# A change to a kernel

A Trainium2 kernel in Tile for eight cores. Each change is traced through the code before it is run; then its result is given, and at the end why.

## The inputs

From the reference program:

~~~python
D_MODEL = 1024
BATCH = 1
SEQ = 512
DEPTH = 2
GRID_W = 64
CTX_LEN = 256
HEAD_DIM = 64
A_HEADS = D_MODEL // 128
A_KV_HEADS = A_HEADS // 4
A_GROUP = A_HEADS // A_KV_HEADS
B_HEADS = D_MODEL // 256
B_VDIM = 2 * HEAD_DIM
A_WIDTH = A_HEADS * HEAD_DIM
B_WIDTH = B_HEADS * B_VDIM
D_MIX = A_WIDTH + B_WIDTH
A_Q = A_HEADS * HEAD_DIM
A_KV = A_KV_HEADS * HEAD_DIM
B_QK = B_HEADS * 2 * HEAD_DIM
B_V = B_HEADS * B_VDIM
COL_SIZES = (A_Q, A_KV, A_KV, B_QK, B_QK, B_V)
D_IN = sum(COL_SIZES)
D_FF = ((8 * D_MODEL // 3 + 127) // 128) * 128
CONV_W = 3
Q_BLOCK = 128
ROPE_THETA = 10000.0
EPS = 1e-6
kernel_name = "hybrid_gqa_diffattn_convffn_dit"
_drawn_inputs = setup_float32
def setup_float32(seed: int = 0) -> dict:
    key = jax.random.key(0)
    ks = jax.random.split(key, 24)
    f32 = jnp.float32
    nrm = lambda k, shape, s: jax.random.normal(k, shape, f32) * s
    return {
        "x": nrm(ks[0], (BATCH, SEQ, D_MODEL), 1.0),
        "c": nrm(ks[1], (BATCH, D_MODEL), 1.0),
        "ctx": nrm(ks[2], (BATCH, CTX_LEN, D_MODEL), 1.0),
        "c_ctx": nrm(ks[3], (D_MODEL,), 1.0),
        "w_ada": nrm(ks[4], (DEPTH, D_MODEL, 6 * D_MODEL), 0.3 * D_MODEL ** -0.5),
        "b_ada": nrm(ks[5], (DEPTH, 6 * D_MODEL), 0.02),
        "g_attn": 1.0 + nrm(ks[6], (DEPTH, D_MODEL), 0.02),
        "w_in": nrm(ks[7], (DEPTH, D_MODEL, D_IN), D_MODEL ** -0.5),
        "g_qa": 1.0 + nrm(ks[8], (DEPTH, HEAD_DIM), 0.02),
        "g_ka": 1.0 + nrm(ks[9], (DEPTH, HEAD_DIM), 0.02),
        "lam_q1": nrm(ks[10], (DEPTH, HEAD_DIM), 0.1),
        "lam_k1": nrm(ks[11], (DEPTH, HEAD_DIM), 0.1),
        "lam_q2": nrm(ks[12], (DEPTH, HEAD_DIM), 0.1),
        "lam_k2": nrm(ks[13], (DEPTH, HEAD_DIM), 0.1),
        "g_sub": 1.0 + nrm(ks[14], (DEPTH, B_VDIM), 0.02),
        "w_o": nrm(ks[15], (DEPTH, D_MIX, D_MODEL), D_MIX ** -0.5),
        "g_ffn": 1.0 + nrm(ks[16], (DEPTH, D_MODEL), 0.02),
        "w_up": nrm(ks[17], (DEPTH, D_MODEL, 2 * D_FF), D_MODEL ** -0.5),
        "conv_w": nrm(ks[18], (DEPTH, CONV_W, 2 * D_FF), CONV_W ** -0.5),
        "conv_b": nrm(ks[19], (DEPTH, 2 * D_FF), 0.02),
        "w_down": nrm(ks[20], (DEPTH, D_FF, D_MODEL), D_FF ** -0.5),
        "g_final": 1.0 + nrm(ks[21], (D_MODEL,), 0.02),
    }
def setup_float32(seed=0):
    import zlib
    import numpy as np
    out = dict(_drawn_inputs(seed))
    spreads = {}
    factors = {'g_attn': 8.0,
     'g_qa': 8.0,
     'g_ka': 8.0,
     'lam_q1': 8.0,
     'lam_k1': 8.0,
     'lam_q2': 4.483,
     'lam_k2': 3.747,
     'g_sub': 8.0,
     'g_ffn': 8.0,
     'conv_b': 8.0,
     'g_final': 2.742}
    for name, (base, spread) in spreads.items():
        noise = np.random.default_rng([zlib.crc32(name.encode()), seed]).standard_normal(out[name].shape)
        drawn = base * np.exp(spread * noise) if base else spread * noise
        out[name] = __import__('jax').numpy.asarray(drawn.astype(out[name].dtype))
    for name, factor in factors.items():
        out[name] = (out[name] * factor).astype(out[name].dtype)
    return out
def setup_inputs():
    return {k: jnp.asarray(v).astype(jnp.bfloat16) for k, v in setup_float32(0).items()}
~~~

## The kernel

This version passes the check below. Parts that the changes do not touch are left out, as marked.

~~~python
import math
import numpy as np
import ml_dtypes
from concourse import mybir
import concourse.bass as bass
BF = mybir.dt.bfloat16
F32 = mybir.dt.float32
HF = mybir.dt.float16
YS = 1.0 / 16
AF = mybir.ActivationFunctionType
ALU = mybir.AluOpType
AX = mybir.AxisListType
G = [list(range(8))]
EPS = 1e-6
D = 1024
NL, NCX = 512, 256
FF = 2816
FS = 352
CT = [(0, 128), (128, 128), (256, 96)]
def input_shard_spec():
    return {}
def _tables():
    ident = np.eye(128, dtype=np.float32)
# ... lines 24 to 33 left out
    rt = np.zeros((128, 128), np.float32)
# ... lines 35 to 43 left out
    col = np.tile(np.arange(64, dtype=np.float32), rows)
# ... lines 45 to 48 left out
    cs = np.stack([np.concatenate([cos, cos], 0), np.concatenate([sin, sin], 0)], 1)
    cs = np.stack([cs, cs * 0.125], 1)
    b = ml_dtypes.bfloat16
    return cb.astype(b), cs.astype(np.float16)
def kernel(tc, ins, outs):
    nc = tc.nc
    out = outs[0]
    V, S, P = nc.vector, nc.scalar, nc.gpsimd
    strict, prev = [False], [None]
    class PE:
        def _do(self, f, a, k):
            i = f(*a, **k)
            if strict[0] and prev[0] is not None:
                tc.add_manual_dep(i.ins, prev[0].ins.name, mybir.DependencyInfo(
                    mybir.DependencyClass.NoSync, mybir.DependencyReason.DATA), reason="order")
            prev[0] = i
            return i
        def matmul(self, *a, **k):
            return self._do(nc.tensor.matmul, a, k)
        def transpose(self, *a, **k):
            return self._do(nc.tensor.transpose, a, k)
    T = PE()
    cbn, csn = _tables()
    cb_d = nc.inline_tensor(cbn, name="cbtab")
    cs_d = nc.inline_tensor(csn, name="cstab")
    pid = nc.sync.partition_id()
    hd = pid // 2
    half = pid & 1
    kvh = pid // 4
    pid_pe = nc.tensor.partition_id()
# ... lines 79 to 83 left out
    with es:
        pool = es.enter_context(tc.sbuf_pool(name="sbuf", bufs=1))
        wk = es.enter_context(tc.sbuf_pool(name="wk", bufs=2))
        pp = es.enter_context(tc.psum_pool(name="ps", bufs=1))
        def sb(name, shape, dt=BF):
            return pool.tile(shape, dt, name=name)
        def tmp(tag, shape, dt=BF, bufs=2):
            n = int(np.prod(shape[1:]))
            tg, full, nb = tag, shape, bufs
            if tag not in ("y", "ss", "pT", "aT", "dg", "dgb", "sm", "nm", "b0", "b8", "bv", "lk", "rl", "nr", "nrc", "nw"):
                if dt == F32:
                    tg, nb, w = "f", 6, 512
                elif n > 512:
                    tg, nb, w = "k", 4, 768
                else:
                    tg, nb, w = "h", 6, 512
                t = wk.tile([128, w], dt, name=tag, tag=tg, bufs=nb)
                v = t[0:shape[0], 0:n]
                if len(shape) == 3:
                    v = v.rearrange("p (a b) -> p a b", a=shape[1])
                return v
            if tag in ("lk", "bv"):
                nb = 1
            return wk.tile(shape, dt, name=tag, tag=tag, bufs=nb)
        bank = pp.tile([128, 8, 512], F32, name="bank")
        nxt = [0, None]
        pinned = set()
        def psum(shape, dt, nb):
            b = nxt[0]
            while b + nb > 8 or any(x in pinned for x in range(b, b + nb)):
                b = 0 if b + nb >= 8 else b + 1
            nxt[0] = (b + nb) % 8
            nxt[1] = set(range(b, b + nb))
            v = bank[0:shape[0], b:b + nb, :].rearrange("p b f -> p (b f)")
            if dt != F32:
                v = v.bitcast(dt)
# ... lines 120 to 122 left out
            return v
        def ps(shape=(128, 512), dt=F32):
            return psum(shape, dt, 1)
        def psb(shape, dt=F32):
            return psum(shape, dt, 2)
        e0 = sb("e0", [128, 8, 4], F32)
# ... lines 129 to 149 left out
        trig = [None]
        def pool_op(i):
            if trig[0] is not None:
                after(i, trig[0], sync=False)
            return i
        def ld(o, i, eng=None):
            return (eng or nc.sync).dma_start(out=o, in_=i)
        def after(x, y, sync=True):
            tc.add_manual_dep(x.ins, y.ins.name, mybir.DependencyInfo(
                mybir.DependencyClass.Sync if sync else mybir.DependencyClass.NoSync, mybir.DependencyReason.DATA), reason="order")
# ... lines 160 to 174 left out
        late = []
        def ldx(t):
            return ld(xt[:, t, :], ins["x"][0, t * 128:(t + 1) * 128, :] if t < 4 else ins["ctx"][0, (t - 4) * 128:(t - 3) * 128, :])
# ... lines 178 to 181 left out
        for t in range(3, 6):
            late.append(ldx(t))
        late.append(ld(rowq[0:2, :].rearrange("p (j d) -> p j d", j=2), ins["g_qa"][:, :].unsqueeze(1).broadcast_to([2, 2, 64])))
        late.append(ld(rowq[2:4, :].rearrange("p (j d) -> p j d", j=2), ins["g_ka"][:, :].unsqueeze(1).broadcast_to([2, 2, 64])))
        win = [dict() for _ in range(2)]
        wtile = {n: sb("w" + n, [128, 8, 192 if n == "v" else 128]) for n in ("ak", "bk", "aq", "bq", "v")}
        def load_win(l):
            d = []
            for nm, off, w in (("bk", 1280 + hd * 128, 128), ("bq", 768 + hd * 128, 128),
                               ("ak", 512 + kvh * 64, 64), ("aq", hd * 128, 128), ("av", 640 + kvh * 64, 64), ("bv", 1792 + hd * 128, 128)):
                if nm == "ak":
                    t = wtile[nm]
                    dst = t[:, :, 0:64]
                elif nm in ("av", "bv"):
                    t = win[l]["v"] = wtile["v"]
                    dst = t[:, :, 0:64] if nm == "av" else t[:, :, 64:192]
                else:
                    t = wtile[nm]
                    dst = t[:]
                win[l][nm] = t
                d.append(ld(dst, ins["w_in"][l, :, bass.ds(off, w)].rearrange("(k p) f -> p k f", p=128)))
                if nm == "ak" and l == 0:
                    pool_op(P.tensor_copy(t[:, :, 64:128], t[:, :, 0:64]))
                elif nm == "ak":
                    d.append(ld(t[:, :, 64:128], ins["w_in"][l, :, bass.ds(off, w)].rearrange("(k p) f -> p k f", p=128)))
            return d
        w0 = load_win(0)
        late += w0[:2]
        cs = sb("cs", [128, 2, 512], HF)
        late.append(ld(cs[:], cs_d[:, 0, :, :]))
        csq = sb("csq", [128, 2, 256], HF)
        late.append(ld(csq[:], cs_d[:, 1, :, bass.ds(half * 256, 256)]))
        late += w0[2:]
        late.append(ld(rowf[0:16, :], ins["g_ffn"][:, :].rearrange("l (k p) -> (l k) p", p=128)))
        late.append(ld(rowf[16:18, :], ins["g_sub"][:, :]))
        wa1t = sb("wa1", [128, 4096])
        wa1 = wa1t[:].rearrange("p (k f) -> p k f", k=8)
        wa2 = wa2t[:].rearrange("p (k f) -> p k f", k=8)
        lamv = sb("lamv", [128, 4, 2, 64])
        for i, n in enumerate(["lam_q1", "lam_k1", "lam_q2", "lam_k2"]):
            late.append(ld(lamv[:, i], ins[n][:, :].flatten().partition_broadcast(128)))
        late.append(ld(wa1, ins["w_ada"][0, :, bass.ds(pid * 512 + 2048, 512)].rearrange("(k p) f -> p k f", p=128)))
        xo = sb("xo", [128, 6, 128])
        late.append(ld(xo[:, 0:4, :], ins["x"][0, :, bass.ds(pid * 128, 128)].rearrange("(t p) f -> p t f", p=128)))
        late.append(ld(xo[:, 4:6, :], ins["ctx"][0, :, bass.ds(pid * 128, 128)].rearrange("(t p) f -> p t f", p=128)))
        crow = sb("crow", [16, 352])
        for l in range(2):
            for gv in range(2):
                b0i = (l * 2 + gv) * 4
                late.append(ld(crow[b0i:b0i + 3, :], ins["conv_w"][l, :, bass.ds(pid * FS + gv * FF, FS)]))
                late.append(ld(crow[b0i + 3:b0i + 4, :], ins["conv_b"][l:l + 1, bass.ds(pid * FS + gv * FF, FS)]))
        wo, wu, wd = [], [], []
        for l in range(2):
# ... lines 235 to 241 left out
        def load_o(l):
            return [ld(wo[l][:], ins["w_o"][l, :, bass.ds(pid * 128, 128)].rearrange("(k p) f -> p k f", p=128))]
        def load_u(l):
            return [ld(wu[l][:, k2 * 4:k2 * 4 + 4, gv, :],
                       ins["w_up"][l, k2 * 512:(k2 + 1) * 512, bass.ds(pid * FS + gv * FF, FS)].rearrange("(k p) f -> p k f", p=128))
                    for gv in range(2) for k2 in range(2)]
        def load_d(l):
            return [ld(wd[l][0:w, i, :], ins["w_down"][l, bass.ds(pid * FS + o, w), :]) for i, (o, w) in enumerate(CT)]
        late += load_o(0) + load_u(0) + load_d(0)
        gfin = sb("gfin", [64, 512])
        ident, blk, rt = cb[:, 0:128], cb[:, 128:256], cb[:, 256:384]
# ... lines 253 to 255 left out
        identh = sb("identh", [128, 128], HF)
# ... lines 257 to 270 left out
        after(act_last, first_tbl, sync=False)
        silv = sil[:].rearrange("p (t k) -> p t k", t=2)
        def nl_tables(behind):
            i = nc.scalar.preload_act_table_set("natural_log_exp_and_others")
            after(i, behind, sync=False)
        nl_tables(act_last)
        def silu_tables(behind):
            i = nc.scalar.preload_act_table_set("silu_and_others")
            after(i, behind, sync=False)
        def warm(n):
            p_ = ps()
            for _ in range(n):
                T.matmul(p_[:], ident, cb[:, 0:512], start=True, stop=True)
        def bcast(dst, src, **kw):
            s = sems.pop(0)
            dst, src = (x if isinstance(x, bass.AP) else x[:] for x in (dst, src))
            n = cc.remote_dma_broadcast_einops(dst, src, remote_sem=s, **kw)
            cc.wait_inc(s, n, acquire=[dst])
            trig[0] = cc.last_trigger
        def ag(dst, src):
            n = len((src if isinstance(src, bass.AP) else src[:]).shape)
            ax = " ".join("abcd"[:n - 1])
            return bcast(dst, src, repeat=f"R p {ax} -> S p R {ax}")
        def ada(w, nj, dst, nm):
            p = ps([128, nj * 2])
            for j in range(nj):
                for k in range(8):
                    T.matmul(p[:, j * 2:j * 2 + 2], w[:, k, j * 128:(j + 1) * 128], silv[:, :, k], start=(k == 0), stop=(k == 7))
            s = sb(nm, [128, nj * 2], F32)
            ev = V.tensor_copy(s[:], p[:])
            ag(dst, s)
            return ev
# ... lines 303 to 313 left out
        mod = sb("mod", [128, 96, 2], F32)
        def mod_in(buf, lo, n):
            V.tensor_tensor(mod[:, lo:lo + n, :], buf[:].rearrange("p r (j t) -> p (r j) t", t=2),
                            bT[:, lo:lo + n].unsqueeze(2).broadcast_to([128, n, 2]), ALU.add)
# ... lines 318 to 320 left out
        shb = [[None, None], [None, None]]
        def mk_sh(l, v, nm):
            t = sb(nm, [128, 8, 2], HF)
            V.tensor_copy(t[:], mod[:, l * 48 + v * 8:l * 48 + v * 8 + 8, :])
            return t
# ... lines 326 to 343 left out
        for nh in range(2):
            ld(gfin[nh * 32:nh * 32 + 32, :], ins["g_final"][nh * 512:nh * 512 + 512].partition_broadcast(32))
        pts = [psb([128, 2, 1024], HF) for _ in range(3)]
        def x_tr(p_, c, t):
            T.transpose(p_[:, c % 2, t * 128:(t + 1) * 128], xnt[t // 2][:, t % 2, c * 128:(c + 1) * 128], identh[:])
        def x_ev(p_, c):
            if c % 8 in (1, 4, 7):
                S.activation(hl0[:, c, :], p_[:, c % 2, 0:512], AF.Identity, scale=gsc0[:, c, 0:1])
                S.activation(hc0[:, c, :], p_[:, c % 2, 512:768], AF.Identity, scale=gsc0[:, c, 1:2])
            else:
                V.tensor_scalar(hl0[:, c, :], p_[:, c % 2, 0:512], gsc0[:, c, 0:1], None, ALU.mult)
                V.tensor_scalar(hc0[:, c, :], p_[:, c % 2, 512:768], gsc0[:, c, 1:2], None, ALU.mult)
# ... lines 356 to 358 left out
        for c in range(6):
            x_ev(pts[c // 2], c)
        pts.append(psb([128, 2, 1024], HF))
        for t in range(6):
            for c in (6, 7):
                x_tr(pts[3], c, t)
        for c in (6, 7):
            x_ev(pts[3], c)
        pr = ps([128, 4], BF)
        T.transpose(pr[:], rowq[:], ident[0:4, 0:4])
        colq = sb("colq", [128, 4], F32)
        V.tensor_copy(colq[:], pr[:])
        gq8 = sb("gq8", [128, 2], F32)
        V.tensor_scalar(gq8[:], colq[:, 0:2], 0.125, None, ALU.mult)
        rtq, rtk, cosq, cosk = [], [], [], []
        def rope_tabs(l):
            gq, gk = colq[:, l:l + 1], colq[:, 2 + l:3 + l]
            a, b_, c_, d_ = sb(f"rtq{l}", [128, 128]), sb(f"rtk{l}", [128, 128]), sb(f"cq{l}", [128, 256], HF), sb(f"ck{l}", [128, 512], HF)
            pool_op(P.tensor_scalar(b_[:], rt, gk, None, ALU.mult))
            pool_op(P.tensor_scalar(d_[:], cs[:, 0], gk, None, ALU.mult))
            pool_op(P.tensor_scalar(a[:], rt, gq, None, ALU.mult))
            pool_op(P.tensor_scalar(c_[:], csq[:, 0], gq, None, ALU.mult))
            rtq.append(a), rtk.append(b_), cosq.append(c_), cosk.append(d_)
        rope_tabs(0)
        kTt = {a: sb("kT" + a, [128, 768], HF) for a in "ab"}
        qTt = {a: sb("qT" + a, [128, 384], HF) for a in "ab"}
        alt = sb("al", [128, 2, 256], HF)
        act = sb("act", [128, 3, 768])
        sdl = xbig[:, 0:4, :].rearrange("p a (b f) -> p (a b) f", b=2)
        sdc = xbig[:, 4:6, :].rearrange("p a (b f) -> p (a b) f", b=4)
        vAB = sb("vAB", [128, 6, 192], HF)
        def qkv_pre(l):
            W = win[l]
            sh = shb[l][0]
            names = ["ak", "bk", "aq", "bq"]
            pb0 = ps([128, 8])
            for i in (1, 3, 0, 2):
                n = names[i]
                for k in range(8):
                    T.matmul(pb0[:, i * 2:i * 2 + 2], W[n][:, k, :], sh[:, k, :], start=(k == 0), stop=(k == 7))
            b0 = tmp("b0", [128, 4, 2], F32)
            V.tensor_copy(b0[:].rearrange("p a t -> p (a t)"), pb0[:])
            b8 = tmp("b8", [128, 2], F32)
            V.tensor_scalar(b8[:], b0[:, 3, :], 0.125, None, ALU.mult)
            return b0, b8
        def qkv(l, hl, hc, hook=None, pre=None):
            last = l == 1
            W = win[l]
            sh = shb[l][0]
            b0, b8 = pre if pre else qkv_pre(l)
            pks, kbs, pins = {}, {}, {}
            pmr = []
            def norms(sq, n, nm):
                pm = psb([128, 768])
                for lo in range(0, n, 512):
                    hi = min(n, lo + 512)
                    T.matmul(pm[:, lo:hi], blk, sq[:, lo:hi], start=True, stop=True)
                lk = tmp(nm, [128, n], F32)
                S.activation(lk[:, 0:n], pm[:, 0:n], AF.Ln, bias=eps_ap)
                S.activation(lk[:, 0:n], lk[:, 0:n], AF.Exp, scale=-0.5)
                return lk
            def rope(a):
                i = 0 if a == "a" else 1
                pk, kb = pks[a], kbs[a]
                prots = [ps([128, 512]), ps([128, 256])]
                pinned.difference_update(pins[a])
                for (lo, n, bi, R, co, si, dst) in (
                        (0, 512, i, rtk[l][:] if a == "a" else rt, cosk[l][:] if a == "a" else cs[:, 0], cs[:, 1], kTt[a]),
                        (512, 256, i + 2, rtq[l][:] if a == "a" else rt, cosq[l][:] if a == "a" else csq[:, 0], csq[:, 1], qTt[a])):
                    prot = prots.pop(0)
                    T.matmul(prot[:], R, kb[:, lo:lo + n], start=True, stop=True)
                    t1 = tmp("t1", [128, 512], F32)
                    t2 = tmp("t2", [128, 512], F32)
                    V.scalar_tensor_tensor(t1[:, 0:n], pk[:, lo:lo + n], b0[:, bi, 0:1], co, ALU.add, ALU.mult)
                    V.tensor_tensor(t2[:, 0:n], prot[:], si, ALU.mult)
                    if a == "a":
                        V.tensor_tensor(t1[:, 0:n], t1[:, 0:n], t2[:, 0:n], ALU.add)
                        V.tensor_tensor(dst[:, 0:n], t1[:, 0:n], pmr[0][:, lo:lo + n], ALU.mult)
                    else:
                        V.tensor_tensor(dst[:, 0:n], t1[:, 0:n], t2[:, 0:n], ALU.add)
            for a in "ba":
                i = 0 if a == "a" else 1
                if a == "a" and last:
                    hook("mid")
                pk = pks[a] = psb([128, 768])
                pins[a] = nxt[1]
                pinned.update(nxt[1])
                for k in range(8):
                    T.matmul(pk[:, 0:512], W[a + "k"][:, k, :], hl[:, k, :], start=(k == 0), stop=(k == 7))
                if a == "a":
                    rope("b")
                    if last:
                        hook("mid2")
                for k in range(8):
                    T.matmul(pk[:, 512:768], W[a + "q"][:, k, :], hl[:, k, bass.ds(half_pe * 256, 256)], start=(k == 0), stop=(k == 7))
                kb = kbs[a] = tmp("kb", [128, 768], HF)
                S.activation(kb[:, 0:512], pk[:, 0:512], AF.Identity, bias=b0[:, i, 0:1])
                S.activation(kb[:, 512:768], pk[:, 512:768], AF.Identity, bias=b0[:, i + 2, 0:1])
                if a == "a":
                    sq = tmp("sqk", [128, 768])
                    S.activation(sq[:, 0:512], pk[:, 0:512], AF.Square, bias=b0[:, 0, 0:1])
                    S.activation(sq[:, 512:768], pk[:, 512:768], AF.Square, bias=b0[:, 2, 0:1])
            m = 256 if last else 384
            def ctx_part(a):
                i = 0 if a == "a" else 1
                pc = ps([128, 384])
                for k in range(8):
                    T.matmul(pc[:, 0:256], W[a + "k"][:, k, :], hc[:, k, :], start=(k == 0), stop=(k == 7))
                if not last:
                    for k in range(8):
                        T.matmul(pc[:, 256:384], W[a + "q"][:, k, :], hc[:, k, bass.ds(half_pe * 128, 128)], start=(k == 0), stop=(k == 7))
                if a == "b":
                    S.activation(kTt[a][:, 512:768], pc[:, 0:256], AF.Identity, bias=b0[:, 1, 1:2])
                    if not last:
                        S.activation(qTt[a][:, 256:384], pc[:, 256:384], AF.Identity, bias=b8[:, 1:2], scale=0.125)
                else:
                    cb_ = tmp("kcb", [128, 384], HF)
                    sc_ = tmp("sqc", [128, 384])
                    S.activation(sc_[:, 0:256], pc[:, 0:256], AF.Square, bias=b0[:, 0, 1:2])
                    V.tensor_scalar(cb_[:, 0:256], pc[:, 0:256], b0[:, 0, 1:2], colq[:, 2 + l:3 + l], ALU.add, ALU.mult)
                    if not last:
                        S.activation(sc_[:, 256:384], pc[:, 256:384], AF.Square, bias=b0[:, 2, 1:2])
                        V.tensor_scalar(cb_[:, 256:384], pc[:, 256:384], b0[:, 2, 1:2], gq8[:, l:l + 1], ALU.add, ALU.mult)
                    lc = norms(sc_, m, "lq")
                    V.tensor_tensor(kTt[a][:, 512:768], cb_[:, 0:256], lc[:, 0:256], ALU.mult)
                    if not last:
                        V.tensor_tensor(qTt[a][:, 256:384], cb_[:, 256:384], lc[:, 256:384], ALU.mult)
            def vbias():
                bv = tmp("bv", [128, 2, 192], F32)
                pbv = ps([128, 2, 192])
                for t in range(2):
                    for k in range(8):
                        T.matmul(pbv[:, t, :], sh[:, k, t:t + 1].broadcast_to([128, 128]), W["v"][:, k, :], start=(k == 0), stop=(k == 7))
                V.tensor_copy(bv[:], pbv[:])
                return bv
            def values(ts):
                for t in ts:
                    pv = ps([128, 2, 192])
                    for j in range(2):
                        tt = t + j
                        for k in range(8):
                            lhs = hl[:, k, tt * 128:(tt + 1) * 128] if tt < 4 else hc[:, k, (tt - 4) * 128:(tt - 3) * 128]
                            T.matmul(pv[:, j, :], lhs, W["v"][:, k, :], start=(k == 0), stop=(k == 7))
                    V.tensor_tensor(vAB[:, t:t + 2, :], pv[:], bvt[0][:, 0 if t < 4 else 1, :].unsqueeze(1).broadcast_to([128, 2, 192]), ALU.add)
            bvt = []
            pmr.append(norms(sq, 768, "lk"))
            if last:
                bvt.append(vbias())
                values([0])
                hook("ctx")
                rope("a")
                values([2])
                strict[0] = False
                ctx_part("b")
            else:
                ctx_part("b")
                rope("a")
            ctx_part("a")
            hb = attend_S(l, "b", 0, 2, 0, None, [0])
            if hook:
                hook(0)
            hb = attend_S(l, "b", 0, 2, 0, hb, [1])
            if not last:
                bvt.append(vbias())
                values([0])
            aTb = attend_T(l, "b", hb, [0], 0)
            ha = attend_S(l, "a", 0, 2, 0, None, [0])
            if not last:
                values([2])
            attend_T(l, "b", hb, [1], 0, aTb)
            ha = attend_S(l, "a", 0, 2, 0, ha, [1])
            values([4])
            aTa = attend_T(l, "a", ha, [0], 0)
            if hook:
                hook(1)
            attend_P(l, "b", aTb, 2, 0, alt)
            attend_T(l, "a", ha, [1], 0, aTa)
            attend_P(l, "a", aTa, 2, 0, alt)
            ag(ra_l[l], alt)
        force = []
        last_exp = [None]
        def attend_S(l, a, q0, nqt, k0, st=None, qts=None):
            kn = 768 - k0
            if st is None:
                st = {}, {}, tmp("sm", [128, 4], F32, 4), tmp("nm", [128, 4], F32, 4)
            pt, dg, sm, nm = st
            for qt in (range(nqt) if qts is None else qts):
                pss = [psb([128, kn]) for _ in range(2)]
                for lo in range(0, kn, 512):
                    hi = min(kn, lo + 512)
                    for j in range(2):
                        r = slice(j * 64, j * 64 + 64)
                        mm = T.matmul(pss[j][:, lo:hi], qTt[a][r, q0 + qt * 128:q0 + (qt + 1) * 128], kTt[a][r, k0 + lo:k0 + hi], start=True, stop=True)
                        if force:
                            after(mm, force.pop(), sync=False)
                for j in range(2):
                    x = qt * 2 + j
                    V.reduce_max(nm[:, x:x + 1], pss[j][:], axis=AX.X, negate=True)
                    pt[j, qt] = tmp("pT", [128, 768], HF, 8)
                    last_exp[0] = S.activation(pt[j, qt][:, 0:kn], pss[j][:], AF.Exp, bias=nm[:, x:x + 1], accum_out=sm[:, x:x + 1])
                V.reciprocal(sm[:, qt * 2:qt * 2 + 2], sm[:, qt * 2:qt * 2 + 2])
                for j in range(2):
                    x = qt * 2 + j
                    if a == "b" and j == 1:
                        dg[j, qt] = tmp("dgb", [128, 128], BF, 2)
                        (P if nqt == 2 else V).tensor_scalar(dg[j, qt][:], ident, sm[:, x:x + 1], nlam[:, l:l + 1], ALU.mult, ALU.mult)
                    else:
                        dg[j, qt] = tmp("dg", [128, 128], HF, 6)
                        (V if a == "a" or nqt == 1 else P).tensor_scalar(dg[j, qt][:], ident, sm[:, x:x + 1], None, ALU.mult)
            return st
        def attend_O(l, a, ptdg, q0, nqt, k0, dst):
            attend_P(l, a, attend_T(l, a, ptdg, range(nqt), k0), nqt, k0, dst)
        def attend_T(l, a, ptdg, qts, k0, aT=None):
            pt, dg = ptdg[0:2]
            nk = 6 - k0 // 128
            if aT is None:
                aT = {j: tmp("aT", [128, 6, 256], HF if a == "a" else BF, 3) for j in range(2 if a == "a" else 1)}
            for qt in qts:
                for j in aT:
                    p_ = psb([128, nk, 128])
                    for i in range(nk):
                        c = i * 128
                        if a == "a":
                            T.matmul(p_[:, i, :], pt[j, qt][:, c:c + 128], dg[j, qt][:], start=True, stop=True)
                        else:
                            T.matmul(p_[:, i, :], pt[0, qt][:, c:c + 128], dg[0, qt][:], start=True, stop=False)
                            T.matmul(p_[:, i, :], pt[1, qt][:, c:c + 128], dg[1, qt][:], start=False, stop=True)
                    o_ = aT[j][:, 0:nk, qt * 128:(qt + 1) * 128]
                    if j == 1:
                        V.tensor_copy(o_, p_[:])
                    else:
                        S.activation(o_, p_[:], AF.Copy)
            return aT
        def attend_P(l, a, aT, nqt, k0, dst):
            qn = nqt * 128
            kts = list(range(k0 // 128, 6))
            nk = len(kts)
            if a == "a":
                po = ps([128, qn])
                for j in range(2):
                    for i, kt in enumerate(kts):
                        T.matmul(po[j * 64:(j + 1) * 64, :], vAB[:, kt, 0:64], aT[j][:, i, 0:qn], start=(i == 0), stop=(i == nk - 1))
                S.activation(dst[:, 0, :], po[:], AF.Copy)
            else:
                po = ps([128, qn])
                for i, kt in enumerate(kts):
                    T.matmul(po[:], vAB[:, kt, 64:192], aT[0][:, i, 0:qn], start=(i == 0), stop=(i == nk - 1))
                sq = tmp("sqd", [128, 256])
                S.activation(sq[:, 0:qn], po[:], AF.Square)
                pm = ps([128, qn])
                T.matmul(pm[:], o128[:], sq[:, 0:qn], start=True, stop=True)
                rs = tmp("rsd", [128, 256], F32)
                S.activation(rs[:, 0:qn], pm[:], AF.Ln, bias=eps_ap)
                last_exp[0] = S.activation(rs[:, 0:qn], rs[:, 0:qn], AF.Exp, scale=-0.5)
                V.scalar_tensor_tensor(dst[:, 1, :], po[:], gsub[:, l:l + 1], rs[:, 0:qn], ALU.mult, ALU.mult)
        def wo_proj(l, buf, o, n, t):
            p_ = ps([128, n])
            for c in range(8):
                h, ab = c % 4, c // 4
                mw = T.matmul(p_[:], wo[l][:, c, :], buf[:, 2 * h:2 * h + 2, ab, :], start=(c == 0), stop=(c == 7))
            V.scalar_tensor_tensor(xres[:, o:o + n], p_[:], own[l][:, 2, t:t + 1], xres[:, o:o + n], ALU.mult, ALU.add)
            return mw
        def send_y(o, n, scale, hdst, sdst, nm):
            sq = tmp("sqy", [128, 512])
            S.activation(sq[:, 0:n], xres[:, o:o + n], AF.Square)
            y = tmp("y", [128, n], HF)
            V.tensor_scalar(y[:], xres[:, o:o + n], scale, None, ALU.mult)
            return lambda: send_b(n, sq, y, hdst, sdst)
        def send_b(n, sq, y, hdst, sdst):
            m = n // 128
            p_ = ps([128, m])
            for t in range(m):
                T.matmul(p_[:, t:t + 1], sq[:, t * 128:(t + 1) * 128], ones[:, 0:1], start=True, stop=True)
            s_ = tmp("ss", [128, m], F32)
            V.tensor_copy(s_[:], p_[:])
            ag(sdst, s_)
            ag(hdst, y)
        I32 = mybir.dt.int32
        def rsqrt_ms(o, ss, p, m):
            x, y, a = (tmp("nw", [128, 4], F32, 6) for _ in range(3))
            x, y, a = x[0:p, 0:m], y[0:p, 0:m], a[0:p, 0:m]
            V.tensor_scalar(x, ss, 1.0 / D, EPS, ALU.mult, ALU.add)
            V.tensor_scalar(y.bitcast(I32), x.bitcast(I32), 1, None, ALU.logical_shift_right)
            V.tensor_scalar(y.bitcast(I32), y.bitcast(I32), -1, 0x5F3759DF, ALU.mult, ALU.add)
            for it in range(3):
                V.tensor_tensor(a, y, y, ALU.mult)
                V.scalar_tensor_tensor(a, a, -0.5, x, ALU.mult, ALU.mult)
                V.scalar_tensor_tensor(o if it == 2 else y, a, 1.5, y, ALU.add, ALU.mult)
        def norm_in(hb, st, n, newton=False, behind=()):
            m = n // 128
            r_ = tmp("nr", [128, 4], F32)
            f_ = V.tensor_reduce(r_[:, 0:m], st[:].rearrange("p r t -> p t r"), axis=AX.X, op=ALU.add)
            rc_ = tmp("nrc", [128, 4], HF)
            if newton:
                rs_ = tmp("nr", [128, 4], F32)
                rsqrt_ms(rs_[:, 0:m], r_[:, 0:m], 128, m)
                V.tensor_scalar(rc_[:, 0:m], rs_[:, 0:m], 1.0 / YS, None, ALU.mult)
            else:
                S.activation(r_[:, 0:m], r_[:, 0:m], AF.Ln, scale=1.0 / D, bias=eps_ap)
                S.activation(rc_[:, 0:m], r_[:, 0:m], AF.Exp, scale=-0.5, bias=epst[:, 1:2])
            p_ = ps([128, n])
            for t in range(m):
                mm = T.matmul(p_[:, t * 128:(t + 1) * 128], rc_[:, t:t + 1].broadcast_to([128, 128]), identh[:], start=True, stop=True)
                if t == 0 and behind:
                    after(mm, behind[0], sync=False)
                    if len(behind) > 1:
                        after(f_, behind[1], sync=False)
            rb_ = tmp("nrb", [128, 512], HF)
            last_exp[0] = S.activation(rb_[:, 0:n], p_[:], AF.Copy)
            for k in range(8):
                i_ = V.tensor_tensor(hb[:, k, :], hb[:, k, :], rb_[:, 0:n], ALU.mult)
            return i_
        def ffn_bias(l):
# ... lines 672 to 682 left out
            return lambda: ffn_bias_b(l, pb0, bf, fx, pin_)
        def ffn_bias_b(l, pb0, bf, fx, pin_):
            pinned.difference_update(pin_)
            for i, (o, w) in enumerate(CT):
# ... lines 687 to 692 left out
            return bf, fx
        def up(l, src, n, t, c0, bf, fx, tiles=(0, 1, 2), mid=None):
            for i in tiles:
                o, w = CT[i]
# ... lines 697 to 722 left out
            def part(c, ts):
                pg = pgs.setdefault(c, None) or psb([128, 2, 512])
                pgs[c] = pg
                for cc_ in range(2):
                    for i in ts:
                        o, w = CT[i]
                        md = T.matmul(pg[:, cc_, 0:n], wd[l][0:w, i, (c + cc_) * 128:(c + cc_ + 1) * 128], act[0:w, i, c0:c0 + n], start=(i == 0), stop=(i == 2))
                return pg, md
# ... lines 731 to 741 left out
        def reduce_in(l, c0, n, rbuf, t):
            p_ = ps([128, n])
            for r_ in range(8):
                mr = T.matmul(p_[:], ident, rbuf[:, r_, :], start=(r_ == 0), stop=(r_ == 7))
            V.scalar_tensor_tensor(xres[:, c0:c0 + n], p_[:], own[l][:, 5, t:t + 1], xres[:, c0:c0 + n], ALU.mult, ALU.add)
            return mr
        hp = tc.high_priority
        pr = ps([128, 18], BF)
        T.transpose(pr[:], rowf[:], ident[0:18, 0:18])
        colf = sb("colf", [128, 18], F32)
        V.tensor_copy(colf[:], pr[:])
        modv = mod[:].rearrange("p (l v c) t -> p l v c t", l=2, v=6)
        own, gsc = [], []
        def late_mod(l):
            o = sb(f"own{l}", [128, 6, 2], F32)
            V.tensor_copy(o[:], modv[:, l, :, bass.ds(pid_v, 1), :].squeeze(2))
            gw = sb(f"gown{l}", [128, 2], F32)
            V.tensor_copy(gw[:, 0:1], cola[:, bass.ds(pid_v + 8 * l, 1)])
            V.tensor_copy(gw[:, 1:2], colf[:, bass.ds(pid_v + 8 * l, 1)])
            g_ = sb(f"gsc{l}_", [128, 2, 2], F32)
            for i, v in enumerate((1, 4)):
                V.tensor_scalar(g_[:, i, :], o[:, v, :], 1.0, gw[:, i:i + 1], ALU.add, ALU.mult)
            V.tensor_scalar(g_[:], g_[:], YS, None, ALU.mult)
            own.append(o)
            gsc.append(g_)
        lam = sb("lam", [128, 2, 2], F32)
        lprod = tmp("lprod", [128, 512], F32)[:, 0:256].rearrange("p (a l d) -> p a l d", a=2, l=2)
        lmv = lamv[:].rearrange("p (a b) l d -> p a b l d", b=2)
        V.tensor_tensor(lprod, lmv[:, :, 0], lmv[:, :, 1], ALU.mult)
        V.reduce_sum(lam[:], lprod, axis=AX.X)
        S.activation(lam[:], lam[:], AF.Exp)
        nlam = sb("nlam", [128, 2], F32)
        lam_init = [0.8 - 0.6 * math.exp(-0.3 * l) for l in range(2)]
        V.tensor_tensor(nlam[:], lam[:, 1, :], lam[:, 0, :], ALU.subtract)
        gsub = sb("gsub", [128, 2], F32)
        for l in range(2):
            V.tensor_scalar(nlam[:, l:l + 1], nlam[:, l:l + 1], -lam_init[l], None, ALU.add)
            V.tensor_scalar(gsub[:, l:l + 1], colf[:, 16 + l:17 + l], 1.0 - lam_init[l], None, ALU.mult)
        xres = sb("xres", [128, 768], F32)
        def hook0(step):
            if step == 0:
                ada(wa1, 4, e1, "se1")
                load_d(1)
                return
            p = psb([128, 768], BF)
            for t in range(6):
                T.transpose(p[:, t * 128:(t + 1) * 128], xo[:, t, :], ident)
            S.activation(xres[:], p[:], AF.Copy)
            ada(wa2, 6, e2, "se2")
            rope_tabs(1)
        qkv(0, hl0, hc0, hook0)
        strict[0] = True
        mod_in(e1, 16, 32)
        shb[0][1] = mk_sh(0, 3, "sh01")
        late_mod(0)
        ac = sb("ac", [128, 2, 128], HF)
        hb = attend_S(0, "b", 256, 1, 512)
        cv = sb("cv", [128, 3, 16], F32)
        wsum = sb("wsum", [128, 3, 4], F32)
        for i, (o, w) in enumerate(CT):
            p = ps([128, 16], BF)
            T.transpose(p[0:w, :], crow[:, o:o + w], ident[0:16, 0:16])
            V.tensor_copy(cv[0:w, i, :], p[0:w, :])
            cvv = cv[0:w, i, :].rearrange("p (g k) -> p g k", k=4)
            V.tensor_reduce(wsum[0:w, i, :], cvv[:, :, 0:3], axis=AX.X, op=ALU.add)
        bf0, fx0 = ffn_bias(0)()
        warm(6)
        with hp():
            wo_proj(0, ra_l[0], 0, 512, 0)
            sy = send_y(0, 512, gsc[0][:, 1, 0:1], h_l[0], st_l[0], "l0")
        aTb = attend_T(0, "b", hb, [0], 512)
        ha = attend_S(0, "a", 256, 1, 512)
        with hp():
            sy()
        aTa = attend_T(0, "a", ha, [0], 512)
        attend_P(0, "b", aTb, 1, 512, ac)
        attend_P(0, "a", aTa, 1, 512, ac)
        ag(ra_c, ac)
# ... lines 820 to 848 left out
        def gate_wd():
            g2r = wa0[:, 4:8, :].bitcast(HF).rearrange("p (h a) (b f) -> p h (a b) f", h=2, b=2)
            for hh in range(2):
                p_ = ps([128, 4, 128])
                for c in range(4):
                    dgt = tmp("dgt", [128, 128], HF)
                    V.tensor_scalar(dgt[:], ident, mod[:, 48 + 40 + hh * 4 + c, 0:1], None, ALU.mult)
                    T.matmul(p_[:, c, :], ones[:], dgt[:], start=True, stop=True)
                S.activation(g2r[:, hh], p_[:], AF.Copy)
            wdg = wd[1].bitcast(HF)
            for i, (o, w) in enumerate(CT):
                pool_op(P.tensor_tensor(wdg[0:w, i, :], wd[1][0:w, i, :], g2r[0:w].rearrange("p a b c -> p (a b c)"), ALU.mult))
            gated.append(wdg)
        bf1, fx1 = fb1()
# ... lines 863 to 868 left out
        syc = []
        def hook1(step):
            if step == "mid":
                with hp():
                    reduce_in(0, 512, 256, rd_c, 1)
                    syc.append(send_y(512, 256, gsc[1][:, 0, 1:2], h_c[1], st_c[1], "c1"))
            elif step == "mid2":
                with hp():
                    syc[0]()
            elif step == "ctx":
                with hp():
                    norm_in(h_c[1], st_c[1], 256)
        qkv(1, h_l[1], h_c[1], hook1, pre1)
        strict[0] = True
        with hp():
            warm(12)
            wo_proj(1, ra_l[1], 0, 512, 0)
            send_y(0, 512, gsc[1][:, 1, 0:1], h_l[2], st_l[2], "l2")()
            xs = sb("xs", [128, 8, 64])
            V.tensor_copy(xs[:].rearrange("p s (u a) -> p s u a", u=4), xres[:, 0:512].rearrange("p (u s a) -> p s u a", u=4, s=8))
            bcast(rrx, xs, rearrange="R p S f -> S p R f")
            warm(6)
            norm_in(h_l[2], st_l[2], 512)
# ... lines 892 to 896 left out
        fin = []
        nxt[0] = (nxt[0] + nxt[0] % 2) % 8
        for q in range(2):
            p_ = ps([64, 512])
            pinned.update(nxt[1])
            for r_ in range(8):
                T.matmul(p_[r_ // 4 * 32:r_ // 4 * 32 + 32, r_ % 4 * 128:r_ % 4 * 128 + 128], rrx[:, r_, q * 32:q * 32 + 32], ident, start=(r_ % 4 == 0), stop=False)
            fin.append(p_)
        sds, pgs = [], {}
        def fpart(q, u, ts):
            if (q, u) not in pgs:
                pgs[q, u] = psb([128, 2, 512])
            pg = pgs[q, u]
            tk = slice((q * 2 + u) * 128, (q * 2 + u + 1) * 128)
            for i in ts:
                w = CT[i][1]
                for nh in range(2):
                    T.matmul(pg[:, nh, :], act[0:w, i, tk], wdg[0:w, i, nh * 512:(nh + 1) * 512], start=(i == 0), stop=(i == 2))
            return pg
# ... lines 916 to 947 left out
~~~

## The check

Each version is built for the chip and then run in the instruction-level simulator with its race detector on. The run must end, and the outputs must be finite and agree with the reference within bounds. A version can fail by a data race, a semaphore race, a deadlock, NaN or inf, wrong values, a read of memory that it has not written, or a refusal by the build. The simulator fills memory that was never written with NaN and refuses most reads of bytes that still belong to an earlier tile. Tile gives a tile its slot at its first write; tiles of one tag take their slots in the order in which the code first writes them, while other ready work may be reordered; a deadlock over slots is found when the kernel is built.

## Change 1, to the kernel above

~~~diff
--- before.py
+++ after.py
@@ -94,7 +94,7 @@
                 if dt == F32:
                     tg, nb, w = "f", 6, 512
                 elif n > 512:
-                    tg, nb, w = "k", 4, 768
+                    tg, nb, w = "k", 6, 768
                 else:
                     tg, nb, w = "h", 6, 512
                 t = wk.tile([128, w], dt, name=tag, tag=tg, bufs=nb)
@@ -207,10 +207,9 @@
             return d
         w0 = load_win(0)
         late += w0[:2]
-        cs = sb("cs", [128, 2, 512], HF)
-        late.append(ld(cs[:], cs_d[:, 0, :, :]))
-        csq = sb("csq", [128, 2, 256], HF)
-        late.append(ld(csq[:], cs_d[:, 1, :, bass.ds(half * 256, 256)]))
+        cs = sb("cs", [128, 2, 768], HF)
+        late.append(ld(cs[:, :, 0:512], cs_d[:, 0, :, :]))
+        late.append(ld(cs[:, :, 512:768], cs_d[:, 1, :, bass.ds(half * 256, 256)]))
         late += w0[2:]
         late.append(ld(rowf[0:16, :], ins["g_ffn"][:, :].rearrange("l (k p) -> (l k) p", p=128)))
         late.append(ld(rowf[16:18, :], ins["g_sub"][:, :]))
@@ -370,15 +369,15 @@
         V.tensor_copy(colq[:], pr[:])
         gq8 = sb("gq8", [128, 2], F32)
         V.tensor_scalar(gq8[:], colq[:, 0:2], 0.125, None, ALU.mult)
-        rtq, rtk, cosq, cosk = [], [], [], []
+        rtabs = []
         def rope_tabs(l):
-            gq, gk = colq[:, l:l + 1], colq[:, 2 + l:3 + l]
-            a, b_, c_, d_ = sb(f"rtq{l}", [128, 128]), sb(f"rtk{l}", [128, 128]), sb(f"cq{l}", [128, 256], HF), sb(f"ck{l}", [128, 512], HF)
-            pool_op(P.tensor_scalar(b_[:], rt, gk, None, ALU.mult))
-            pool_op(P.tensor_scalar(d_[:], cs[:, 0], gk, None, ALU.mult))
-            pool_op(P.tensor_scalar(a[:], rt, gq, None, ALU.mult))
-            pool_op(P.tensor_scalar(c_[:], csq[:, 0], gq, None, ALU.mult))
-            rtq.append(a), rtk.append(b_), cosq.append(c_), cosk.append(d_)
+            m_ = {}
+            for nm, src, col in (("rk", rt, 2 + l), ("dk", ident, 2 + l), ("rq", rt, l), ("dq", ident, l)):
+                m_[nm] = sb(f"{nm}{l}", [128, 128], HF)
+                pool_op(P.tensor_scalar(m_[nm][:], src, colq[:, col:col + 1], None, ALU.mult))
+            rtabs.append(m_)
+        rth = sb("rth", [128, 128], HF)
+        V.tensor_copy(rth[:], rt)
         rope_tabs(0)
         kTt = {a: sb("kT" + a, [128, 768], HF) for a in "ab"}
         qTt = {a: sb("qT" + a, [128, 384], HF) for a in "ab"}
@@ -406,10 +405,9 @@
             W = win[l]
             sh = shb[l][0]
             b0, b8 = pre if pre else qkv_pre(l)
-            pks, kbs, pins = {}, {}, {}
-            pmr = []
+            kbs, rb = {}, {}
             def norms(sq, n, nm):
-                pm = psb([128, 768])
+                pm = ps([128, n]) if n <= 512 else psb([128, 768])
                 for lo in range(0, n, 512):
                     hi = min(n, lo + 512)
                     T.matmul(pm[:, lo:hi], blk, sq[:, lo:hi], start=True, stop=True)
@@ -417,38 +415,40 @@
                 S.activation(lk[:, 0:n], pm[:, 0:n], AF.Ln, bias=eps_ap)
                 S.activation(lk[:, 0:n], lk[:, 0:n], AF.Exp, scale=-0.5)
                 return lk
-            def rope(a):
-                i = 0 if a == "a" else 1
-                pk, kb = pks[a], kbs[a]
-                prots = [ps([128, 512]), ps([128, 256])]
-                pinned.difference_update(pins[a])
-                for (lo, n, bi, R, co, si, dst) in (
-                        (0, 512, i, rtk[l][:] if a == "a" else rt, cosk[l][:] if a == "a" else cs[:, 0], cs[:, 1], kTt[a]),
-                        (512, 256, i + 2, rtq[l][:] if a == "a" else rt, cosq[l][:] if a == "a" else csq[:, 0], csq[:, 1], qTt[a])):
-                    prot = prots.pop(0)
-                    T.matmul(prot[:], R, kb[:, lo:lo + n], start=True, stop=True)
-                    t1 = tmp("t1", [128, 512], F32)
-                    t2 = tmp("t2", [128, 512], F32)
-                    V.scalar_tensor_tensor(t1[:, 0:n], pk[:, lo:lo + n], b0[:, bi, 0:1], co, ALU.add, ALU.mult)
-                    V.tensor_tensor(t2[:, 0:n], prot[:], si, ALU.mult)
-                    if a == "a":
-                        V.tensor_tensor(t1[:, 0:n], t1[:, 0:n], t2[:, 0:n], ALU.add)
-                        V.tensor_tensor(dst[:, 0:n], t1[:, 0:n], pmr[0][:, lo:lo + n], ALU.mult)
-                    else:
-                        V.tensor_tensor(dst[:, 0:n], t1[:, 0:n], t2[:, 0:n], ALU.add)
+            def rope_v(a):
+                kc, ks = tmp("kc", [128, 768], HF), tmp("ks", [128, 768], HF)
+                V.tensor_tensor(kc[:], kbs[a][:], cs[:, 0], ALU.mult)
+                V.tensor_tensor(ks[:], kbs[a][:], cs[:, 1], ALU.mult)
+                rb[a] = kc, ks
+            def rope_p(a, lk=None):
+                kc, ks = rb[a]
+                pr_ = psb([128, 768])
+                m_ = rtabs[l]
+                for lo, hi, r_, d_ in ((0, 512, "rk", "dk"), (512, 768, "rq", "dq")):
+                    r_, d_ = (m_[r_][:], m_[d_][:]) if a == "a" else (rth[:], identh[:])
+                    T.matmul(pr_[:, lo:hi], d_, kc[:, lo:hi], start=True, stop=False)
+                    T.matmul(pr_[:, lo:hi], r_, ks[:, lo:hi], start=False, stop=True)
+                if a == "a":
+                    V.tensor_tensor(kTt[a][:, 0:512], pr_[:, 0:512], lk[:, 0:512], ALU.mult)
+                    V.tensor_tensor(qTt[a][:, 0:256], pr_[:, 512:768], lk[:, 512:768], ALU.mult)
+                else:
+                    S.activation(kTt[a][:, 0:512], pr_[:, 0:512], AF.Copy)
+                    S.activation(qTt[a][:, 0:256], pr_[:, 512:768], AF.Copy)
             for a in "ba":
                 i = 0 if a == "a" else 1
                 if a == "a" and last:
                     hook("mid")
-                pk = pks[a] = psb([128, 768])
-                pins[a] = nxt[1]
-                pinned.update(nxt[1])
+                pk = psb([128, 768])
+                if a == "a":
+                    pinned.update(nxt[1])
+                    pin_ = nxt[1]
                 for k in range(8):
                     T.matmul(pk[:, 0:512], W[a + "k"][:, k, :], hl[:, k, :], start=(k == 0), stop=(k == 7))
                 if a == "a":
-                    rope("b")
+                    rope_p("b")
                     if last:
                         hook("mid2")
+                    pinned.difference_update(pin_)
                 for k in range(8):
                     T.matmul(pk[:, 512:768], W[a + "q"][:, k, :], hl[:, k, bass.ds(half_pe * 256, 256)], start=(k == 0), stop=(k == 7))
                 kb = kbs[a] = tmp("kb", [128, 768], HF)
@@ -458,6 +458,7 @@
                     sq = tmp("sqk", [128, 768])
                     S.activation(sq[:, 0:512], pk[:, 0:512], AF.Square, bias=b0[:, 0, 0:1])
                     S.activation(sq[:, 512:768], pk[:, 512:768], AF.Square, bias=b0[:, 2, 0:1])
+                rope_v(a)
             m = 256 if last else 384
             def ctx_part(a):
                 i = 0 if a == "a" else 1
@@ -479,10 +480,12 @@
                     if not last:
                         S.activation(sc_[:, 256:384], pc[:, 256:384], AF.Square, bias=b0[:, 2, 1:2])
                         V.tensor_scalar(cb_[:, 256:384], pc[:, 256:384], b0[:, 2, 1:2], gq8[:, l:l + 1], ALU.add, ALU.mult)
-                    lc = norms(sc_, m, "lq")
-                    V.tensor_tensor(kTt[a][:, 512:768], cb_[:, 0:256], lc[:, 0:256], ALU.mult)
-                    if not last:
-                        V.tensor_tensor(qTt[a][:, 256:384], cb_[:, 256:384], lc[:, 256:384], ALU.mult)
+                    def fin_():
+                        lc = norms(sc_, m, "lq")
+                        V.tensor_tensor(kTt[a][:, 512:768], cb_[:, 0:256], lc[:, 0:256], ALU.mult)
+                        if not last:
+                            V.tensor_tensor(qTt[a][:, 256:384], cb_[:, 256:384], lc[:, 256:384], ALU.mult)
+                    return fin_
             def vbias():
                 bv = tmp("bv", [128, 2, 192], F32)
                 pbv = ps([128, 2, 192])
@@ -501,35 +504,38 @@
                             T.matmul(pv[:, j, :], lhs, W["v"][:, k, :], start=(k == 0), stop=(k == 7))
                     V.tensor_tensor(vAB[:, t:t + 2, :], pv[:], bvt[0][:, 0 if t < 4 else 1, :].unsqueeze(1).broadcast_to([128, 2, 192]), ALU.add)
             bvt = []
-            pmr.append(norms(sq, 768, "lk"))
             if last:
+                rope_p("a", norms(sq, 768, "lk"))
+                bvt.append(vbias())
+                values([0, 2])
+                hook("ctx")
+                ctx_part("b")
+                fin_ = ctx_part("a")
+                hb = attend_S(l, "b", 0, 2, 0, None, [0])
+                fin_()
+                hook(0)
+                hb = attend_S(l, "b", 0, 2, 0, hb, [1])
+                values([4])
+            else:
+                ctx_part("b")
+                hb = attend_S(l, "b", 0, 2, 0, None, [0])
+                rope_p("a", norms(sq, 768, "lk"))
+                fin_ = ctx_part("a")
+                hook(0)
+                fin_()
+                hb = attend_S(l, "b", 0, 2, 0, hb, [1])
                 bvt.append(vbias())
                 values([0])
-                hook("ctx")
-                rope("a")
-                values([2])
-                strict[0] = False
-                ctx_part("b")
-            else:
-                ctx_part("b")
-                rope("a")
-            ctx_part("a")
-            hb = attend_S(l, "b", 0, 2, 0, None, [0])
-            if hook:
-                hook(0)
-            hb = attend_S(l, "b", 0, 2, 0, hb, [1])
-            if not last:
-                bvt.append(vbias())
-                values([0])
-            aTb = attend_T(l, "b", hb, [0], 0)
             ha = attend_S(l, "a", 0, 2, 0, None, [0])
             if not last:
                 values([2])
+            aTb = attend_T(l, "b", hb, [0], 0)
+            ha = attend_S(l, "a", 0, 2, 0, ha, [1])
+            if not last:
+                values([4])
             attend_T(l, "b", hb, [1], 0, aTb)
-            ha = attend_S(l, "a", 0, 2, 0, ha, [1])
-            values([4])
             aTa = attend_T(l, "a", ha, [0], 0)
-            if hook:
+            if not last:
                 hook(1)
             attend_P(l, "b", aTb, 2, 0, alt)
             attend_T(l, "a", ha, [1], 0, aTa)
@@ -764,22 +770,23 @@
             V.tensor_scalar(g_[:], g_[:], YS, None, ALU.mult)
             own.append(o)
             gsc.append(g_)
-        lam = sb("lam", [128, 2, 2], F32)
-        lprod = tmp("lprod", [128, 512], F32)[:, 0:256].rearrange("p (a l d) -> p a l d", a=2, l=2)
-        lmv = lamv[:].rearrange("p (a b) l d -> p a b l d", b=2)
-        V.tensor_tensor(lprod, lmv[:, :, 0], lmv[:, :, 1], ALU.mult)
-        V.reduce_sum(lam[:], lprod, axis=AX.X)
-        S.activation(lam[:], lam[:], AF.Exp)
-        nlam = sb("nlam", [128, 2], F32)
-        lam_init = [0.8 - 0.6 * math.exp(-0.3 * l) for l in range(2)]
-        V.tensor_tensor(nlam[:], lam[:, 1, :], lam[:, 0, :], ALU.subtract)
-        gsub = sb("gsub", [128, 2], F32)
-        for l in range(2):
-            V.tensor_scalar(nlam[:, l:l + 1], nlam[:, l:l + 1], -lam_init[l], None, ALU.add)
-            V.tensor_scalar(gsub[:, l:l + 1], colf[:, 16 + l:17 + l], 1.0 - lam_init[l], None, ALU.mult)
         xres = sb("xres", [128, 768], F32)
+        nlam, gsub = sb("nlam", [128, 2], F32), sb("gsub", [128, 2], F32)
+        def lambdas():
+            lam = sb("lam", [128, 2, 2], F32)
+            lprod = tmp("lprod", [128, 512], F32)[:, 0:256].rearrange("p (a l d) -> p a l d", a=2, l=2)
+            lmv = lamv[:].rearrange("p (a b) l d -> p a b l d", b=2)
+            V.tensor_tensor(lprod, lmv[:, :, 0], lmv[:, :, 1], ALU.mult)
+            V.reduce_sum(lam[:], lprod, axis=AX.X)
+            S.activation(lam[:], lam[:], AF.Exp)
+            lam_init = [0.8 - 0.6 * math.exp(-0.3 * l) for l in range(2)]
+            V.tensor_tensor(nlam[:], lam[:, 1, :], lam[:, 0, :], ALU.subtract)
+            for l in range(2):
+                V.tensor_scalar(nlam[:, l:l + 1], nlam[:, l:l + 1], -lam_init[l], None, ALU.add)
+                V.tensor_scalar(gsub[:, l:l + 1], colf[:, 16 + l:17 + l], 1.0 - lam_init[l], None, ALU.mult)
         def hook0(step):
             if step == 0:
+                lambdas()
                 ada(wa1, 4, e1, "se1")
                 load_d(1)
                 return
@@ -789,8 +796,8 @@
             S.activation(xres[:], p[:], AF.Copy)
             ada(wa2, 6, e2, "se2")
             rope_tabs(1)
+        strict[0] = True
         qkv(0, hl0, hc0, hook0)
-        strict[0] = True
         mod_in(e1, 16, 32)
         shb[0][1] = mk_sh(0, 3, "sh01")
         late_mod(0)
@@ -879,7 +886,6 @@
                 with hp():
                     norm_in(h_c[1], st_c[1], 256)
         qkv(1, h_l[1], h_c[1], hook1, pre1)
-        strict[0] = True
         with hp():
             warm(12)
             wo_proj(1, ra_l[1], 0, 512, 0)
~~~

### Trace

1. Hunks in the diff's order.
   - Tag "k" goes from 4 to 6 slots of [128, 768] 2-byte elements.
   - `csq` is merged into `cs`, now [128, 2, 768], with two loads.
   - The lists `rtq`, `rtk`, `cosq`, `cosk` become dicts `rk`, `dk`, `rq`, `dq`, all [128, 128] HF. A new tile `rth` is a copy of `rt`.
   - `norms` takes one bank for n <= 512.
   - `rope` splits into `rope_v` (SBUF products) and `rope_p` (two accumulated matmuls per column range). Only the "a" `pk` is pinned.
   - `ctx_part("a")` returns a closure `fin_`.
   - The order of hooks, scores, values and transposes changes at the end of `qkv`.
   - The lambda block moves into `lambdas()`, called by `hook0(0)`.
   - `strict[0] = True` moves ahead of `qkv(0, ...)`, and the later switches go.

2. Space. "k" adds 2 x 1536 = 3072 bytes per partition. The merged cosine table takes 3072 against 2048 + 1024, so nothing changes. Per layer the old tables took 256 + 256 + 512 + 1024 = 2048 bytes and the new ones take 4 x 256 = 1024, which saves 2048 over two layers. `rth` adds 256. The net is +1280 bytes; the total cannot be formed from the printed lines, and the growth is small.

3. `cs` coverage. Columns 0:512 come from `cs_d[:, 0, :, :]`, shape [128, 2, 512]. Columns 512:768 come from `cs_d[:, 1, :, bass.ds(half * 256, 256)]`, shape [128, 2, 256]. Every byte that `cs[:, 0]` and `cs[:, 1]` read is written, and the q columns still carry the factor from `cs * 0.125`.

4. Is R(k·sin) the same as (Rk)·sin? It is if both rows of a rotated pair hold one sine. `np.concatenate([sin, sin], 0)` repeats the block, but how `rt` pairs rows is left out, so this is not guessed. The gain: `rk` scales row p of `rt`, which is the contraction index, and `dk` scales the diagonal. That matches the old `rtk` and `cosk`. Operands are all HF, and the Pool operations read and write SBUF only.

5. PSUM of `rope_p`. `pr_` is two banks: 0:512 is the first bank and 512:768 lies in the second. In each, the first matmul has `start=True` and the second `start=False`, so the clear of one range leaves the other bank's bits alone. The Trainium skill's PSUM page gives that clear one bank and the written quadrants. The adds are sound.

6. Can `pr_` for "b" fall on the open `pk` of "a"? `pk` is filled in 0:512, then `rope_p("b")` and `hook("mid2")` allocate, then 512:768 is filled. `pinned.update(nxt[1])` stands before these, and the difference is taken only after both, so `psum` skips the two banks. The "b" `pk` has all its readers, the two `kb` activations, before the next allocation. No overlap.

7. Slots of "k" in one `qkv`: kb(b), kc(b), ks(b), kb(a), sqk, kc(a) fill six; ks(a) is the seventh and takes kb(b)'s slot. The last reader of kb(b) is `V.tensor_tensor(ks[:], kbs[a][:], cs[:, 1], ALU.mult)` inside `rope_v("b")`, written earlier. Under the strict PE order nothing later on the TensorE queue is needed to free it. This closes.

8. `fin_` keeps `cb_` and `sc_` in tag "h" (6 slots) across one `attend_S` and `hook(0)`. `attend_S` uses `pT`, `sm`, `nm`, `dg`, `dgb`, all with own tags; `lprod` is F32 and uses "f". No pressure arises. `kTt["a"][:, 512:768]` is written by `fin_()` before the first `attend_S(l, "a", ...)` in both branches.

9. In layer 1, `hook("ctx")` comes before `ctx_part("b")`, so `hc` is normalised before use. `hook1` has no branch for step 0 or 1, so dropping its call with 1 loses nothing.

10. Moved reads: who writes `nlam` and `gsub` before their first reader? In the old text `V.tensor_tensor(nlam[:], lam[:, 1, :], lam[:, 0, :], ALU.subtract)` stood ahead of `qkv(0, hl0, hc0, hook0)`. Now only `lambdas()` writes them, called at `if step == 0:` in `hook0`. Walking `qkv(0)`'s else branch by hand:
    - `ctx_part("b")` touches neither.
    - `hb = attend_S(l, "b", 0, 2, 0, None, [0])` runs with l = 0, nqt = 2, qt = 0. For j = 0, x = 0, `dg` uses only `sm`. For j = 1, x = 1, the test `a == "b" and j == 1` is true, and the line issued is `(P if nqt == 2 else V).tensor_scalar(dg[j, qt][:], ident, sm[:, x:x + 1], nlam[:, l:l + 1], ALU.mult, ALU.mult)`. It reads `nlam[:, 0:1]`.
    - `rope_p("a", ...)` and `fin_ = ctx_part("a")` follow.
    - Only then does `hook(0)` call `lambdas()`.

    So the first read of `nlam` precedes every write of it in the code.

11. Could the dependency tracker put the write first? Dependencies follow the traced order. A read with no earlier writer takes no edge from a later write; the later write is instead ordered behind the read. `nlam, gsub = sb(...)` only makes the tiles; a `tile()` call writes nothing, and a slot comes with the first write. No other printed line writes `nlam`. The read therefore meets memory without a value of its own on every schedule: NaN from the fill, or another tile's bytes.

12. The later readers are served. `attend_S(..., hb, [1])` and all of layer 1 come after `hook(0)`, and `gsub` is first read in `attend_P(l, "b", ...)`, after it as well. The fault is confined to `dgb` of qt = 0 in layer 0, which `attend_T` would then multiply into half the tokens.

13. Weighing. The rotation algebra, banks, slots and pins hold as far as printed. The unwritten `nlam` read in step 10 does not depend on timing and comes early in layer 0, before any output could be compared. The expected stop is a refusal of a read of never-written memory. A builder that rejects the unallocated tile is a lesser possibility, and NaN would be its consequence only if the read were let through.

Verdict before the run: it reads memory that it has not written, or goes out of bounds (chance of passing: 4 in 100).

### Result

The version read memory that it had not written, or went out of bounds.

~~~text
concourse.bass_interp.WorkerFailure: Worker process crashed during simulation: 1 (exit code 1), 2 (exit code 1), 3 (exit code 1), 4 (exit code 1), 5 (exit code 1), 6 (exit code 1), 7 (exit code 1), 8 (exit code 1)
Worker 1 raised RuntimeError: Attempt to read data for sbuf tensor nlam_374 (id: 85) accessed memory that's uninitialized
(The other workers' errors are in this exception's `raised`, and on stderr.)
~~~

## Trying a fix

Step 10 found this fault: `nlam_374` is the tile that `lambdas()` fills, and the uninitialized read is the `dgb` operand of layer 0's first `attend_S`. The repair must write `nlam` ahead of that call. A separate hook step just before it keeps the lambda block deferred inside `qkv`.

~~~diff
--- before.py
+++ after.py
@@ -519,4 +519,5 @@
             else:
                 ctx_part("b")
+                hook("lam")
                 hb = attend_S(l, "b", 0, 2, 0, None, [0])
                 rope_p("a", norms(sq, 768, "lk"))
@@ -786,6 +787,8 @@
                 V.tensor_scalar(gsub[:, l:l + 1], colf[:, 16 + l:17 + l], 1.0 - lam_init[l], None, ALU.mult)
         def hook0(step):
+            if step == "lam":
+                lambdas()
+                return
             if step == 0:
-                lambdas()
                 ada(wa1, 4, e1, "se1")
                 load_d(1)
~~~

`lambdas()` now writes all of `nlam` before its first reader, and `gsub` before `attend_P`. It adds no tile, no PSUM bank and no TensorE instruction; `lprod` takes a free slot of tag "f". Only layer 0's branch calls the new step, so `hook1` is untouched. The remaining risk is a fault that the crash hid: the rotation with `rt` partly left out, fp16 rounding in the new products, or the strict order in left-out lines. Chance of passing: 84 in 100.

The patched version passed the check.

The run confirms that `nlam` is written before its first read; it does not prove any other hunk by itself, and the patched version was not run on a chip. The patch cures the fault and adds no order beyond the missing one. It gives up only deferring the lambda block past the first "b" scores; ahead of `qkv(0, hl0, hc0, hook0)` would also do. The cause's "`dgb` operand" is loose: `nlam` is an operand of the operation that writes `dgb`.

## Why change 1 failed

The deciding rule, from the code and the message: for most reads, this one included, a tile needs a written value before its first read in program order, and `sb("nlam", ...)` writes nothing. In the earlier passing kernel the lambda block stood before `qkv(0, ...)` and protected the read.

A chip would be harmed too (not run): nothing in the code gives `nlam` a value by then, so `dgb` would take whatever SBUF held, and the map for qt = 0 would be wrong.

The trace in hindsight. The verdict before the run was right. Steps 10 and 11 decided it, and both hold.

Step 1 is false at "become dicts": `rk`, `dk`, `rq` and `dq` are the keys of one dict per layer, kept in the list `rtabs`, and each key holds a [128, 128] HF tile. Nothing later rests on it.

Step 8 is false at "across one `attend_S` and `hook(0)`": layer 0 crosses `hook(0)` alone, layer 1 one `attend_S` alone. Its conclusion on tag "h" stands.

Step 12 is false at "half the tokens": qt = 0 is 128 of the core's 256 latent queries; the 128 context queries use a later, written `nlam`, so 128 of 384.

Step 4 left open how `rt` pairs rows; the patched version, with the same rotation, passed, which supports the algebra. It also supports the conclusions of steps 2, 5, 6 and 7. The trace named no second fault, and the run showed none.

To carry over. When a block that writes a tile is moved into a hook, walk each branch in code order and check that the hook call precedes the tile's first reader, including readers inside helpers that were reordered in the same change.
